# A change to a kernel

A Trainium2 kernel in Tile for eight cores. Each change is traced through the code before it is run; then its result is given, and at the end why.

## The inputs

From the reference program:

~~~python
D_MODEL = 1024
BATCH = 1
SEQ = 2048
DEPTH = 1
N_MIXERS = 4
EPS = 1e-6
D_FF = 4 * D_MODEL
A_CHUNK = 128
A_GROUPS = 8
A_WIDTH = D_MODEL
A_GDIM = A_WIDTH // A_GROUPS
B_WIDTH = D_MODEL
B_KSIZE = 3
C_WINDOWS = (2, 4, 8, 16)
C_GROUPS = len(C_WINDOWS)
C_GDIM = D_MODEL // C_GROUPS
D_HEADS = 16
D_LAT = 128
D_VDIM = D_MODEL // D_HEADS
D_IDX_HEADS = 8
D_IDX_DIM = 64
D_TOPK_MAX = 256
D_QBLOCK = 128
D_SPLITS = (D_HEADS * D_LAT,
            D_HEADS * D_LAT + D_LAT,
            D_HEADS * D_LAT + D_LAT + D_IDX_HEADS * D_IDX_DIM,
            D_HEADS * D_LAT + D_LAT + D_IDX_HEADS * D_IDX_DIM + D_IDX_DIM)
D_IN_COLS = D_SPLITS[-1] + D_IDX_HEADS
kernel_name = "hybrid_interleaved_sgu_conv_pool_dsa"
_drawn_inputs = setup_float32
def setup_float32(seed: int = 0) -> dict:
    key = jax.random.key(0)
    ks = iter(jax.random.split(key, 32))
    nA, nB, nC, nD = _type_counts()
    f32 = jnp.float32
    def nrm(shape, scale):
        return jax.random.normal(next(ks), shape, f32) * scale
    def gain(shape):
        return 1.0 + 0.02 * jax.random.normal(next(ks), shape, f32)
    return {
        "x": jax.random.normal(next(ks), (BATCH, SEQ, D_MODEL), f32),
        "norm_mix_g": gain((DEPTH, D_MODEL)),
        "norm_mlp_g": gain((DEPTH, D_MODEL)),
        "final_g": gain((D_MODEL,)),
        "a_w_in": nrm((nA, D_MODEL, 2 * A_WIDTH), D_MODEL ** -0.5),
        "a_v_g": gain((nA, A_WIDTH)),
        "a_w_s": nrm((nA, A_GROUPS, A_CHUNK, A_CHUNK), A_CHUNK ** -0.5),
        "a_b_s": gain((nA, A_GROUPS, A_CHUNK)),
        "a_w_out": nrm((nA, A_WIDTH, D_MODEL), A_WIDTH ** -0.5),
        "b_w_in": nrm((nB, D_MODEL, 3 * B_WIDTH), D_MODEL ** -0.5),
        "b_conv_w": nrm((nB, B_KSIZE, 1, B_WIDTH), B_KSIZE ** -0.5),
        "b_w_out": nrm((nB, B_WIDTH, D_MODEL), B_WIDTH ** -0.5),
        "c_w_in": nrm((nC, D_MODEL, D_MODEL), D_MODEL ** -0.5),
        "c_w_grp": nrm((nC, C_GROUPS, C_GDIM, C_GDIM), C_GDIM ** -0.5),
        "c_scale": gain((nC, D_MODEL)),
        "d_w_in": nrm((nD, D_MODEL, D_IN_COLS), D_MODEL ** -0.5),
        "d_kv_g": gain((nD, D_LAT)),
        "d_w_uv": nrm((nD, D_HEADS, D_LAT, D_VDIM), D_LAT ** -0.5),
        "d_w_out": nrm((nD, D_HEADS * D_VDIM, D_MODEL), (D_HEADS * D_VDIM) ** -0.5),
        "mlp_w1": nrm((DEPTH, D_MODEL, D_FF), D_MODEL ** -0.5),
        "mlp_w2": nrm((DEPTH, D_FF, D_MODEL), D_FF ** -0.5),
    }
def setup_float32(seed=0):
    import zlib
    import numpy as np
    out = dict(_drawn_inputs(seed))
    spreads = {}
    factors = {'norm_mix_g': 3.306,
     'norm_mlp_g': 12.53,
     'final_g': 9.009,
     'a_v_g': 26.976,
     'a_b_s': 18.958}
    for name, (base, spread) in spreads.items():
        noise = np.random.default_rng([zlib.crc32(name.encode()), seed]).standard_normal(out[name].shape)
        drawn = base * np.exp(spread * noise) if base else spread * noise
        out[name] = __import__('jax').numpy.asarray(drawn.astype(out[name].dtype))
    for name, factor in factors.items():
        out[name] = (out[name] * factor).astype(out[name].dtype)
    return out
def setup_inputs():
    return {k: jnp.asarray(v).astype(jnp.bfloat16) for k, v in setup_float32(0).items()}
~~~

## The kernel

This version passes the check below.

~~~python
from concourse import mybir, bass
from concourse.libnrt import PhysicalAddress, get_dma_mask_from_physical, logical_to_physical_core_id
from concourse.masks import make_identity
BF = mybir.dt.bfloat16
F32 = mybir.dt.float32
ACT = mybir.ActivationFunctionType
ALU = mybir.AluOpType
EPS = 1e-6
ENG = mybir.EngineType
N_ARMS = 128
PIECES = [(0, 64, 2), (64, 32, 4), (96, 32, 4)]
def input_shard_spec():
    return {"x": (None, ("core_a", "core_b", "hbm"), None)}
def kernel(tc, ins, outs):
    nc = tc.nc
    x = ins["x"][0]
    w_in = ins["a_w_in"][0]
    w_s = ins["a_w_s"][0]
    w_out = ins["a_w_out"][0]
    w1 = ins["mlp_w1"][0]
    w2 = ins["mlp_w2"][0]
    out = outs[0][0]
    pid = nc.sync.partition_id()
    with (
        tc.sbuf_pool(name="w", bufs=22) as wp,
        tc.sbuf_pool(name="c", bufs=1) as cp,
        tc.sbuf_pool(name="a", bufs=1) as ap,
        tc.psum_pool(name="ps", bufs=1) as pp,
    ):
        def mm_ps():
            return pp.tile([128, 512], F32, name="mm", tag="bank", bufs=8)
        def tr_ps(n=4):
            return pp.tile([128, n, 128], BF, name="tr", tag="bank", bufs=8)
        small = cp.tile([8, 3, 128], BF, name="small")
        nc.scalar.dma_start(out=small[:, 0, :], in_=ins["norm_mix_g"][0].rearrange("(k p) -> k p", p=128))
        nc.scalar.preload_act_table(ACT.Sqrt)
        w_in_r = w_in.rearrange("(k p) c -> p k c", p=128)
        vblk, ublk, oblk, w1blk, w2blk = [], [], [], [], []
        for b in range(4):
            vblk.append(wp.tile([128, 2, 1024], BF, name="wblk"))
        def load_v(k):
            nc.sync.dma_start(out=vblk[k // 2][:, k % 2, :], in_=w_in_r[:, k, 1024:2048])
        xb = [ap.tile([128, 1024], BF, name=f"xb{t}") for t in range(2)]
        xp = [ap.tile([128, 1024 // H], BF, name=f"xp{p}") for p, (_, _, H) in enumerate(PIECES)]
        fgp = {H: cp.tile([128, 1024 // H], BF, name=f"fgp{H}") for H in (2, 4)}
        ws = cp.tile([128, 8, 128], BF, name="ws")
        vg = cp.tile([128, 1024], BF, name="vg")
        fg = cp.tile([128, 1024], BF, name="fg")
        with tc.manual_schedule(engines={ENG.SP}):
            nc.sync.dma_start(out=xb[0][:], in_=x[0:128, :])
            load_v(0)
            nc.sync.dma_start(out=xb[1][:], in_=x[128:256, :])
            for k in range(1, 8):
                load_v(k)
            for i in range(4):
                t_ = wp.tile([128, 4, 512], BF, name="wblk")
                c, kh = i // 2, i % 2
                nc.sync.dma_start(out=t_[:], in_=w_in_r[:, 4 * kh:4 * kh + 4, c * 512:(c + 1) * 512])
                ublk.append(t_)
                if i == 1:
                    nc.sync.dma_start(out=vg[:], in_=ins["a_v_g"][0].partition_broadcast(128))
            nc.sync.dma_start(out=ws[:], in_=w_s.rearrange("g t s -> t g s"))
            w_out_r = w_out.rearrange("(k p) c -> p k c", p=128)
            for b in range(4):
                t_ = wp.tile([128, 2, 1024], BF, name="wblk")
                nc.sync.dma_start(out=t_[:], in_=w_out_r[:, 2 * b:2 * b + 2, :])
                oblk.append(t_)
            w1_r = w1.rearrange("(k p) c -> p k c", p=128)
            for b in range(16):
                t_ = wp.tile([128, 8, 256], BF, name="wblk")
                nc.sync.dma_start(out=t_[:], in_=w1_r[:, :, b * 256:(b + 1) * 256])
                w1blk.append(t_)
            w2_r = w2.rearrange("(k p) c -> p k c", p=128)
            for b in range(16):
                t_ = wp.tile([128, 2, 1024], BF, name="wblk")
                nc.sync.dma_start(out=t_[:], in_=w2_r[:, 2 * b:2 * b + 2, :])
                w2blk.append(t_)
            nc.sync.dma_start(out=fg[:], in_=ins["final_g"][:].partition_broadcast(128))
            for H, t_ in fgp.items():
                n, w = 128 // H, 1024 // H
                for h in range(H):
                    nc.sync.dma_start(out=t_[n * h:n * h + n, :], in_=ins["final_g"][h * w:(h + 1) * w].partition_broadcast(n))
        warm = cp.tile([128, 512], BF, name="warm")
        nc.vector.memset(warm[:], 0.0)
        ident = cp.tile([128, 128], BF, name="ident")
        make_identity(nc, ident[:])
        triu = cp.tile([128, 128], BF, name="triu")
        nc.gpsimd.memset(triu[:], 1.0)
        nc.gpsimd.affine_select(out=triu[:], in_=triu[:], compare_op=ALU.is_ge, fill=0.0, base=0,
                                pattern=[[1, 128]], channel_multiplier=-1)
        epst = cp.tile([128, 1], F32, name="epst")
        nc.vector.memset(epst[:], EPS)
        pair, pairb = {}, {}
        for H in (2, 4):
            n = 128 // H
            m = cp.tile([128, 128], BF, name=f"pairb{H}")
            nc.gpsimd.tensor_copy(m[:, 0:n], ident[:, 0:n])
            for h in range(1, H):
                nc.gpsimd.tensor_tensor(m[:, 0:n], m[:, 0:n], ident[:, n * h:n * h + n], ALU.add)
            for h in range(1, H):
                nc.gpsimd.tensor_copy(m[:, n * h:n * h + n], m[:, 0:n])
            pairb[H] = m
        pair[4] = cp.tile([128, 128], F32, name="pair4")
        nc.gpsimd.tensor_copy(pair[4][:], pairb[4][:])
        nc.gpsimd.dma_start(out=small[:, 1, :], in_=ins["norm_mlp_g"][0].rearrange("(k p) -> k p", p=128))
        nc.gpsimd.dma_start(out=small[:, 2, :], in_=ins["a_b_s"][0])
        for p, (r0, n, H) in enumerate(PIECES):
            w = 1024 // H
            for h in range(H):
                nc.gpsimd.dma_start(out=xp[p][n * h:n * h + n, :], in_=x[128 + r0:128 + r0 + n, h * w:(h + 1) * w])
        junk = cp.tile([128, 1024], BF, name="junk")
        junkv = cp.tile([128, 512], BF, name="junkv")
        def rstd_of(ms, name, ms2=None):
            r = ap.tile([128, 1], F32, name=name)
            bias = epst
            if ms2 is not None:
                bias = ap.tile([128, 1], F32, name=name + "e")
                nc.vector.tensor_scalar(bias[:], ms, EPS, None, ALU.add)
                ms = ms2
            nc.scalar.activation(r[:], ms, ACT.Sqrt, bias=bias[:])
            nc.vector.reciprocal(r[:], r[:])
            return r
        H = [slice(0, 512), slice(512, 1024)]
        xT = [ap.tile([128, 8, 128], BF, name=f"xT{t}") for t in range(2)]
        usT = [ap.tile([128, 8, 128], BF, name=f"usT{t}") for t in range(2)]
        x1T = ap.tile([128, 8, 2, 128], BF, name="x1T")
        smT = cp.tile([128, 3, 8], F32, name="smT")
        v = [ap.tile([128, 1024], BF, name=f"v{t}", tag=f"p{t}") for t in range(2)]
        vh = [ap.tile([128, 1024], BF, name=f"vh{t}", tag=f"q{t}") for t in range(2)]
        u = [ap.tile([128, 1024], BF, name=f"u{t}") for t in range(2)]
        us = [ap.tile([128, 1024], BF, name=f"us{t}", tag=f"p{t}") for t in range(2)]
        x1 = [ap.tile([128, 1024], F32, name="x10")]
        x1b = [ap.tile([128, 1024], BF, name="x1b0", tag="q0")]
        rstd1, rr2 = [None, None], [None, None]
        order = tc.manual_schedule(engines={ENG.PE, ENG.DVE, ENG.Activation})
        with order:
            wps = mm_ps()
            for _ in range(5):
                nc.tensor.matmul(wps[:], warm[:, 0:128], warm[:], start=True, stop=True)
            def small_T(j0, j1):
                ps = tr_ps(3)
                for j in range(j0, j1):
                    nc.tensor.transpose(ps[:, j, 0:8], small[:, j, :], ident[0:8, 0:8])
                nc.vector.tensor_copy(smT[:, j0:j1, :], ps[:, j0:j1, 0:8])
            def transposes(src):
                out_ = []
                for i in range(2):
                    ps = tr_ps()
                    for k in range(4):
                        nc.tensor.transpose(ps[:, k, :], src[:, (4 * i + k) * 128:(4 * i + k + 1) * 128], ident[:])
                    out_.append(ps)
                return out_
            def do_xT(t):
                ps = transposes(xb[t])
                for ks in (slice(0, 2), slice(2, 4)):
                    nc.vector.tensor_tensor(xT[t][:, ks, :], ps[0][:, ks, :],
                                            smT[:, 0, ks].unsqueeze(2).to_broadcast([128, 2, 128]), ALU.mult)
                for k in range(4, 8):
                    nc.scalar.activation(xT[t][:, k, :], ps[1][:, k - 4, :], ACT.Copy, scale=smT[:, 0, k:k + 1])
            ms1 = [ap.tile([128, 1], F32, name=f"ms1{t}") for t in range(2)]
            def do_ms1(t):
                nc.scalar.activation(junk[:], xb[t][:], ACT.Square, scale=1.0 / 32.0, accum_out=ms1[t][:])
            vps = [[mm_ps() for _ in range(2)] for _ in range(2)]
            def do_v(t, k):
                for c in range(2):
                    nc.tensor.matmul(vps[t][c][:], xT[t][:, k, :], vblk[k // 2][:, k % 2, H[c]], start=k == 0, stop=k == 7)
            do_ms1(0)
            small_T(0, 1)
            do_xT(0)
            do_v(0, 0)
            do_xT(1)
            do_v(0, 1)
            for k in range(2, 8):
                do_v(1, k - 2)
                do_v(0, k)
            do_v(1, 6)
            do_v(1, 7)
            rstd1[0] = rstd_of(ms1[0][:], "rstd10")
            do_ms1(1)
            rstd1[1] = rstd_of(ms1[1][:], "rstd11")
            msv = ap.tile([128, 2, 2], F32, name="msv")
            for t in range(2):
                for c in range(2):
                    nc.scalar.activation(v[t][:, H[c]], vps[t][c][:], ACT.Gelu_apprx_tanh, scale=rstd1[t][:])
                    nc.vector.scalar_tensor_tensor(junkv[:], v[t][:, H[c]], 1.0 / 1024.0, v[t][:, H[c]], ALU.mult,
                                                   ALU.mult, accum_out=msv[:, c, t:t + 1])
            sv = ap.tile([128, 2], F32, name="sv")
            nc.vector.tensor_tensor(sv[:], msv[:, 0, :], msv[:, 1, :], ALU.add)
            nc.scalar.activation(sv[:], sv[:], ACT.Sqrt, bias=epst[:])
            nc.vector.reciprocal(sv[:], sv[:])
            def do_vh(t):
                nc.vector.scalar_tensor_tensor(vh[t][:], v[t][:], sv[:, t:t + 1], vg[:], ALU.mult, ALU.mult)
            def do_u(t, c):
                ps = mm_ps()
                for k in range(8):
                    nc.tensor.matmul(ps[:], xT[t][:, k, :], ublk[2 * c + k // 4][:, k % 4, :], start=k == 0, stop=k == 7)
                nc.scalar.activation(u[t][:, H[c]], ps[:], ACT.Gelu_apprx_tanh, scale=rstd1[t][:])
            def do_s(t):
                sps = [mm_ps(), mm_ps()]
                for g in range(8):
                    nc.tensor.matmul(sps[g // 4][:, (g % 4) * 128:(g % 4 + 1) * 128], wsT[:, g, :],
                                     vh[t][:, g * 128:(g + 1) * 128], start=True, stop=True)
                for g in range(8):
                    gs = slice(g * 128, (g + 1) * 128)
                    nc.vector.scalar_tensor_tensor(us[t][:, gs], sps[g // 4][:, (g % 4) * 128:(g % 4 + 1) * 128],
                                                   smT[:, 2, g:g + 1], u[t][:, gs], ALU.add, ALU.mult)
            def do_usT(t):
                ps = transposes(us[t])
                i = 1 - t
                nc.vector.tensor_copy(usT[t][:, 4 * t:4 * t + 4, :], ps[t][:])
                nc.scalar.copy(usT[t][:, 4 * i:4 * i + 4, :], ps[i][:])
            ms2 = [ap.tile([128, 2], F32, name=f"ms2{t}") for t in range(2)]
            def do_wout(t, c):
                ps = mm_ps()
                for k in range(8):
                    nc.tensor.matmul(ps[:], usT[t][:, k, :], oblk[k // 2][:, k % 2, H[c]], start=k == 0, stop=k == 7)
                nc.vector.tensor_tensor(x1b[t][:, H[c]], ps[:], xb[t][:, H[c]], ALU.add)
                nc.vector.tensor_tensor(x1[t][:, H[c]], ps[:], xb[t][:, H[c]], ALU.add)
                nc.scalar.activation(junk[:, H[c]], x1[t][:, H[c]], ACT.Square, scale=1.0 / 32.0, accum_out=ms2[t][:, c:c + 1])
            x1p = [ap.tile([128, 1024 // H], F32, name=f"x1p{p}") for p, (_, _, H) in enumerate(PIECES)]
            x1pb = [ap.tile([128, 1024 // H], BF, name=f"x1pb{p}") for p, (_, _, H) in enumerate(PIECES)]
            ms2p = ap.tile([128, 3], F32, name="ms2p")
            rr2p = ap.tile([128, 3], F32, name="rr2p")
            def do_wout_p(p):
                r0, n, H = PIECES[p]
                w = 1024 // H
                ps = mm_ps()
                for k in range(8):
                    for h in range(H):
                        nc.tensor.matmul(ps[n * h:n * h + n, 0:w], usT[1][:, k, r0:r0 + n],
                                         oblk[k // 2][:, k % 2, h * w:(h + 1) * w], start=k == 0, stop=k == 7,
                                         tile_position=(0, n * h))
                nc.vector.tensor_tensor(x1pb[p][:], ps[:, 0:w], xp[p][:], ALU.add)
                nc.vector.tensor_tensor(x1p[p][:], ps[:, 0:w], xp[p][:], ALU.add)
                nc.scalar.activation(junk[:, 0:w], x1p[p][:], ACT.Square, scale=1.0 / 32.0, accum_out=ms2p[:, p:p + 1])
            def pair_sum(ps, ms, H, name):
                n = ms.shape[-1]
                hi = ap.tile([128, n], BF, name=name + "h")
                lo = ap.tile([128, n], BF, name=name + "l")
                nc.vector.tensor_copy(hi[:], ms)
                nc.vector.tensor_tensor(lo[:], ms, hi[:], ALU.subtract)
                return lambda: (nc.tensor.matmul(ps, pairb[H][:], hi[:], start=True, stop=False),
                                nc.tensor.matmul(ps, pairb[H][:], lo[:], start=False, stop=True))
            def do_rr2_p(stage):
                if stage == 0:
                    ps = mm_ps()
                    rr2_pair.append(pair_sum(ps[:, 0:1], ms2p[:, 0:1], 2, "rr2a"))
                    rr2_pair.append(pair_sum(ps[:, 1:3], ms2p[:, 1:3], 4, "rr2b"))
                    rr2_pair.append(ps)
                    return
                rr2_pair[0]()
                rr2_pair[1]()
                nc.vector.tensor_scalar(rr2p[:], rr2_pair[2][:, 0:3], EPS, None, ALU.add)
                nc.vector.reciprocal(rr2p[:], rr2p[:])
            rr2_pair = []
            def do_x1T_p():
                todo = []
                for ps_, some in ((tr_ps(), (0,)), (tr_ps(), (1, 2))):
                    i = 0
                    for p in some:
                        for j in range(8 // PIECES[p][2]):
                            nc.tensor.transpose(ps_[:, i + j, :], x1pb[p][:, j * 128:(j + 1) * 128], ident[:])
                        todo.append((p, ps_, i))
                        i += 8 // PIECES[p][2]
                for p, ps_, i in todo:
                    r0, n, H = PIECES[p]
                    J = 8 // H
                    src = ps_[:, i:i + J, :].rearrange("c j (h n) -> c h j n", h=H)
                    dst = x1T[:, :, 1, r0:r0 + n].rearrange("c (h j) n -> c h j n", h=H)
                    g = smT[:, 1, :].rearrange("c (h j) -> c h j", h=H)
                    nc.vector.tensor_tensor(dst, src, g.unsqueeze(3).to_broadcast([128, H, J, n]), ALU.mult)
            def do_rr2(t):
                r = ap.tile([128, 1], F32, name=f"rr2{t}")
                nc.vector.scalar_tensor_tensor(r[:], ms2[t][:, 0:1], EPS, ms2[t][:, 1:2], ALU.add, ALU.add)
                nc.vector.reciprocal(r[:], r[:])
                rr2[t] = r
            def do_x1T(t):
                ps = transposes(x1b[t])
                for k in range(4):
                    nc.scalar.activation(x1T[:, k, t, :], ps[0][:, k, :], ACT.Copy, scale=smT[:, 1, k:k + 1])
                nc.vector.tensor_tensor(x1T[:, 4:8, t, :], ps[1][:],
                                        smT[:, 1, 4:8].unsqueeze(2).to_broadcast([128, 4, 128]), ALU.mult)
            do_u(0, 0)
            do_u(1, 0)
            do_vh(0)
            do_u(0, 1)
            small_T(1, 3)
            wsT_ps = tr_ps(8)
            for g in range(8):
                nc.tensor.transpose(wsT_ps[:, g, :], ws[:, g, :], ident[:])
            wsT = cp.tile([128, 8, 128], BF, name="wsT")
            nc.vector.tensor_tensor(wsT[:], wsT_ps[:], triu[:].unsqueeze(1).to_broadcast([128, 8, 128]), ALU.mult)
            do_vh(1)
            do_s(0)
            do_u(1, 1)
            do_usT(0)
            do_s(1)
            do_wout(0, 0)
            do_usT(1)
            do_wout(0, 1)
            do_wout_p(0)
            do_rr2(0)
            do_x1T(0)
            do_wout_p(1)
            do_wout_p(2)
            aT = ap.tile([128, 32, 2, 128], BF, name="aT")
            aps = {}
            def up(b, t):
                if b not in aps:
                    aps[b] = mm_ps()
                for j in range(2):
                    for k in range(8):
                        w = w1blk[b][:, k, j * 128:(j + 1) * 128]
                        if t is None:
                            nc.tensor.matmul(aps[b][:, j * 256:(j + 1) * 256], w,
                                             x1T[:, k, :, :].rearrange("p a b -> p (a b)"), start=k == 0, stop=k == 7)
                        else:
                            o = j * 256 + t * 128
                            nc.tensor.matmul(aps[b][:, o:o + 128], w, x1T[:, k, t, :], start=k == 0, stop=k == 7)
            def sq(b):
                rl = ap.tile([128, 512], BF, name="rl", bufs=3)
                nc.scalar.activation(rl[:], aps[b][:], ACT.Relu)
                nc.vector.tensor_tensor(aT[:, 2 * b:2 * b + 2, :, :].rearrange("p j t n -> p (j t n)"), rl[:], rl[:], ALU.mult)
            up(0, 0)
            up(1, 0)
            do_x1T_p()
            do_rr2_p(0)
            up(2, 0)
            up(3, 0)
            for b in range(4):
                up(b, 1)
                sq(b)
            do_rr2_p(1)
            for b in range(4, 16):
                up(b, None)
                sq(b)
            nc.scalar.preload_act_table(ACT.Sqrt)
            ev = ap.tile([128, 8, 1024], BF, name="every")
            evp = [ap.tile([128, 8, 1024 // H], BF, name=f"everyp{p}") for p, (_, _, H) in enumerate(PIECES[:2])]
            evl = ap.tile([128, 2, 1024], BF, name="everyl")
            minel = ap.tile([128, 256], BF, name="minel")
            x2 = ap.tile([128, 1024], F32, name="x2")
            xg = ap.tile([128, 1024], F32, name="xg")
            ms3 = ap.tile([128, 2], F32, name="ms3")
            ms3p = ap.tile([128, 3, 2], F32, name="ms3p")
            r3p = ap.tile([128, 3], F32, name="r3p")
            def send(cc, parts, sem, lands):
                for arm in tc.SwitchCoreId([ENG.Pool], n=N_ARMS):
                    node, rank = arm.node_id_4, arm.logical % 8
                    if rank == 0:
                        cc.wait_entry_barrier(synchronizes=lands)
                        total = 0
                        for r in range(1, 8):
                            src = logical_to_physical_core_id(arm.logical + r, node)
                            total += len(parts) * get_dma_mask_from_physical(src, arm.pa.phys).bit_count()
                        cc.wait_inc(sem, total, acquire=lands)
                    else:
                        dst = logical_to_physical_core_id(arm.logical - rank, node)
                        pa = PhysicalAddress.from_phys(dst, node_id=node)
                        for dst_of, src_ap in parts:
                            cc.remote_dma(dst_of(rank), src_ap, remote_sem=sem, pid=pa.pnc, routing_id=pa.rid,
                                          dma_engine_mask=get_dma_mask_from_physical(arm.pa.phys, dst))
            out_t = out.rearrange("(r t p) f -> t p r f", t=2, p=128)
            out_r = out.rearrange("(r t) f -> t r f", r=8)
            def down_p(p, c, nch, k0, k1, ps):
                r0, n, H = PIECES[p]
                w = 1024 // H
                cw = w // nch
                for k in range(k0, k1):
                    for h in range(H):
                        nc.tensor.matmul(ps[n * h:n * h + n, 0:cw], aT[:, k, 1, r0:r0 + n],
                                         w2blk[k // 2][:, k % 2, h * w + c * cw:h * w + c * cw + cw],
                                         start=k == 0, stop=k == 31, tile_position=(0, n * h))
            def evac_p(p, c, nch, ps):
                cw = 1024 // PIECES[p][2] // nch
                cs = slice(c * cw, c * cw + cw)
                o = 512 * (p % 2)
                x2p, xgp = x2[:, o:o + 512], xg[:, o:o + 512]
                nc.vector.scalar_tensor_tensor(x2p[:, cs], ps[:, 0:cw], rr2p[:, p:p + 1], x1p[p][:, cs], ALU.mult, ALU.add)
                nc.scalar.activation(junk[:, cs], x2p[:, cs], ACT.Square, scale=1.0 / 32.0, accum_out=ms3p[:, p, c:c + 1])
                nc.vector.tensor_tensor(xgp[:, cs], x2p[:, cs], fgp[PIECES[p][2]][:, cs], ALU.mult)
            def norm_p(p, nch):
                r0, n, H = PIECES[p]
                w = 1024 // H
                if p < 2:
                    sums[p][1]()
                    ps = sums[p][0]
                else:
                    ps = mm_ps()
                    nc.tensor.matmul(ps[:, 0:1], pair[H][:], ms3p[:, p, 0:1], start=True, stop=True)
                r = r3p[:, p:p + 1]
                nc.scalar.activation(r, ps[:, 0:1], ACT.Sqrt, bias=epst[:])
                nc.vector.reciprocal(r, r)
                xgp = xg[:, 512 * (p % 2):512 * (p % 2) + w]
                m = evp[p][:, 0, :] if p < 2 else minel[:]
                nc.scalar.activation(m[:, 0:w // 2], xgp[:, 0:w // 2], ACT.Copy, scale=r)
                nc.vector.tensor_scalar(m[:, w // 2:w], xgp[:, w // 2:w], r, None, ALU.mult)
            def store_p(p, engines):
                r0, n, H = PIECES[p]
                w = 1024 // H
                for h in range(H):
                    e, c = engines[h % len(engines)]
                    e.dma_start(out=out_r[128 + r0:128 + r0 + n, :, h * w:(h + 1) * w], in_=evp[p][n * h:n * h + n, :, :], cond=c)
            on_sp = (nc.sync, pid == 0)
            pid_act = nc.scalar.partition_id()
            on_act = (nc.scalar, pid_act == 0)
            with tc.collective(replica_groups=[list(range(8))], shared_outs=[t[:, 1:8, :] for t in [ev] + evp] + [evl[:]], sems=4) as cc:
                yps = [mm_ps(), mm_ps()]
                for k in range(32):
                    for c in range(2):
                        nc.tensor.matmul(yps[c][:], aT[:, k, 0, :], w2blk[k // 2][:, k % 2, H[c]], start=k == 0, stop=k == 31)
                for c in range(2):
                    ps = yps[c]
                    nc.vector.scalar_tensor_tensor(x2[:, H[c]], ps[:], rr2[0][:], x1[0][:, H[c]], ALU.mult, ALU.add)
                    nc.scalar.activation(junk[:, H[c]], x2[:, H[c]], ACT.Square, scale=1.0 / 32.0, accum_out=ms3[:, c:c + 1])
                    nc.vector.tensor_tensor(xg[:, H[c]], x2[:, H[c]], fg[:, H[c]], ALU.mult)
                r3 = rstd_of(ms3[:, 0:1], "rstd3", ms3[:, 1:2])
                nc.scalar.activation(ev[:, 0, H[0]], xg[:, H[0]], ACT.Copy, scale=r3[:])
                nc.vector.tensor_scalar(ev[:, 0, H[1]], xg[:, H[1]], r3[:], None, ALU.mult)
                send(cc, [(lambda r: ev[:, r, :], ev[:, 0, :])], cc.sems[0], [ev[:, 1:8, :]])
                nc.sync.dma_start(out=out_t[0], in_=ev[:], cond=pid == 0)
                def finish_p(p, nch, engines):
                    norm_p(p, nch)
                    if p < 2:
                        send(cc, [(lambda r: evp[p][:, r, :], evp[p][:, 0, :])], cc.sems[1 + p], [evp[p][:, 1:8, :]])
                        store_p(p, engines)
                        return
                    send(cc, [(lambda r, h=h: evl[32 * (r % 4):32 * (r % 4) + 32, r // 4, 256 * h:256 * h + 256], minel[32 * h:32 * h + 32, :])
                              for h in range(4)], cc.sems[1 + p], [evl[:]])
                    out_l = out.rearrange("(j i t) f -> j i t f", j=2, i=4)
                    nc.scalar.dma_start(out=out_l[0, 0, 224:256, :].rearrange("n (h w) -> h n w", h=4), in_=minel[:], cond=pid_act == 0)
                    nc.sync.dma_start(out=out_l[0, 1:4, 224:256, :], in_=evl[32:128, 0, :], cond=pid == 0)
                    nc.scalar.dma_start(out=out_l[1, :, 224:256, :], in_=evl[:, 1, :], cond=pid_act == 0)
                NCH = [2, 1, 1]
                sums = {}
                for p in range(3):
                    for c in range(NCH[p]):
                        ps = mm_ps()
                        down_p(p, c, NCH[p], 0, 18, ps)
                        if p and c == 0:
                            finish_p(p - 1, NCH[p - 1], [on_sp])
                        down_p(p, c, NCH[p], 18, 32, ps)
                        evac_p(p, c, NCH[p], ps)
                    if p < 2:
                        if NCH[p] == 2:
                            nc.vector.tensor_tensor(ms3p[:, p, 0:1], ms3p[:, p, 0:1], ms3p[:, p, 1:2], ALU.add)
                        ps = mm_ps()
                        sums[p] = (ps, pair_sum(ps[:, 0:1], ms3p[:, p, 0:1], PIECES[p][2], f"ms3{p}"))
                finish_p(2, NCH[2], [on_sp, on_act, on_sp, on_sp])
~~~

## The check

Each version is built for the chip and then run in the instruction-level simulator with its race detector on. The run must end, and the outputs must be finite and agree with the reference within bounds. A version can fail by a data race, a semaphore race, a deadlock, NaN or inf, wrong values, a read of memory that it has not written, or a refusal by the build. The simulator fills memory that was never written with NaN and refuses most reads of bytes that still belong to an earlier tile. Tile gives a tile its slot at its first write; tiles of one tag take their slots in the order in which the code first writes them, while other ready work may be reordered; a deadlock over slots is found when the kernel is built.

## Change 1, to the kernel above

~~~diff
--- before.py
+++ after.py
@@ -42,10 +42,10 @@
             nc.sync.dma_start(out=vblk[k // 2][:, k % 2, :], in_=w_in_r[:, k, 1024:2048])
         xb = [ap.tile([128, 1024], BF, name=f"xb{t}") for t in range(2)]
         xp = [ap.tile([128, 1024 // H], BF, name=f"xp{p}") for p, (_, _, H) in enumerate(PIECES)]
-        fgp = {H: cp.tile([128, 1024 // H], BF, name=f"fgp{H}") for H in (2, 4)}
-        ws = cp.tile([128, 8, 128], BF, name="ws")
-        vg = cp.tile([128, 1024], BF, name="vg")
-        fg = cp.tile([128, 1024], BF, name="fg")
+        fgp = {}
+        ws = cp.tile([128, 8, 128], BF, name="ws", tag="ws")
+        wsT = cp.tile([128, 8, 128], BF, name="wsT")
+        vg = cp.tile([128, 1024], BF, name="vg", tag="g")
         with tc.manual_schedule(engines={ENG.SP}):
             nc.sync.dma_start(out=xb[0][:], in_=x[0:128, :])
             load_v(0)
@@ -75,6 +75,9 @@
                 t_ = wp.tile([128, 2, 1024], BF, name="wblk")
                 nc.sync.dma_start(out=t_[:], in_=w2_r[:, 2 * b:2 * b + 2, :])
                 w2blk.append(t_)
+            fg = cp.tile([128, 1024], BF, name="fg", tag="g")
+            fgp[2] = cp.tile([128, 512], BF, name="fgp2", tag="ws")
+            fgp[4] = cp.tile([128, 256], BF, name="fgp4")
             nc.sync.dma_start(out=fg[:], in_=ins["final_g"][:].partition_broadcast(128))
             for H, t_ in fgp.items():
                 n, w = 128 // H, 1024 // H
@@ -123,11 +126,11 @@
         H = [slice(0, 512), slice(512, 1024)]
         xT = [ap.tile([128, 8, 128], BF, name=f"xT{t}") for t in range(2)]
         usT = [ap.tile([128, 8, 128], BF, name=f"usT{t}") for t in range(2)]
-        x1T = ap.tile([128, 8, 2, 128], BF, name="x1T")
+        x1T = ap.tile([128, 8, 2, 128], BF, name="x1T", tag="x1T")
         smT = cp.tile([128, 3, 8], F32, name="smT")
         v = [ap.tile([128, 1024], BF, name=f"v{t}", tag=f"p{t}") for t in range(2)]
         vh = [ap.tile([128, 1024], BF, name=f"vh{t}", tag=f"q{t}") for t in range(2)]
-        u = [ap.tile([128, 1024], BF, name=f"u{t}") for t in range(2)]
+        u = [ap.tile([128, 1024], BF, name=f"u{t}", tag=f"u{t}") for t in range(2)]
         us = [ap.tile([128, 1024], BF, name=f"us{t}", tag=f"p{t}") for t in range(2)]
         x1 = [ap.tile([128, 1024], F32, name="x10")]
         x1b = [ap.tile([128, 1024], BF, name="x1b0", tag="q0")]
@@ -250,9 +253,12 @@
                     return
                 rr2_pair[0]()
                 rr2_pair[1]()
-                nc.vector.tensor_scalar(rr2p[:], rr2_pair[2][:, 0:3], EPS, None, ALU.add)
-                nc.vector.reciprocal(rr2p[:], rr2p[:])
+                nc.vector.tensor_scalar(inv_rr2[:], rr2_pair[2][:, 0:3], EPS, None, ALU.add)
+                nc.vector.reciprocal(rr2p[:], inv_rr2[:])
+                nc.vector.tensor_scalar(rr2s[:], rr2p[:, 2:3], 1.0 / 32.0, None, ALU.mult)
             rr2_pair = []
+            inv_rr2 = ap.tile([128, 3], F32, name="inv_rr2")
+            rr2s = ap.tile([128, 1], F32, name="rr2s")
             def do_x1T_p():
                 todo = []
                 for ps_, some in ((tr_ps(), (0,)), (tr_ps(), (1, 2))):
@@ -288,7 +294,6 @@
             wsT_ps = tr_ps(8)
             for g in range(8):
                 nc.tensor.transpose(wsT_ps[:, g, :], ws[:, g, :], ident[:])
-            wsT = cp.tile([128, 8, 128], BF, name="wsT")
             nc.vector.tensor_tensor(wsT[:], wsT_ps[:], triu[:].unsqueeze(1).to_broadcast([128, 8, 128]), ALU.mult)
             do_vh(1)
             do_s(0)
@@ -337,9 +342,9 @@
             nc.scalar.preload_act_table(ACT.Sqrt)
             ev = ap.tile([128, 8, 1024], BF, name="every")
             evp = [ap.tile([128, 8, 1024 // H], BF, name=f"everyp{p}") for p, (_, _, H) in enumerate(PIECES[:2])]
-            evl = ap.tile([128, 2, 1024], BF, name="everyl")
+            evl = ap.tile([32, 7, 1024], BF, name="everyl")
             minel = ap.tile([128, 256], BF, name="minel")
-            x2 = ap.tile([128, 1024], F32, name="x2")
+            x2 = ap.tile([128, 1024], F32, name="x2", tag="x1T")
             xg = ap.tile([128, 1024], F32, name="xg")
             ms3 = ap.tile([128, 2], F32, name="ms3")
             ms3p = ap.tile([128, 3, 2], F32, name="ms3p")
@@ -370,7 +375,17 @@
                     for h in range(H):
                         nc.tensor.matmul(ps[n * h:n * h + n, 0:cw], aT[:, k, 1, r0:r0 + n],
                                          w2blk[k // 2][:, k % 2, h * w + c * cw:h * w + c * cw + cw],
-                                         start=k == 0, stop=k == 31, tile_position=(0, n * h))
+                                         start=k == 0 and p < 2, stop=k == 31, tile_position=(0, n * h))
+            xs = ap.tile([128, 256], F32, name="xs", tag="u0")
+            xs2 = ap.tile([128, 2, 256], BF, name="xs2", tag="u1")
+            xs_hi, xs_lo = xs2[:, 0, :], xs2[:, 1, :]
+            def make_xs():
+                nc.vector.tensor_scalar(xs[:], x1p[2][:], inv_rr2[:, 2:3], None, ALU.mult)
+                nc.vector.tensor_copy(xs_hi, xs[:])
+                nc.vector.tensor_tensor(xs_lo, xs[:], xs_hi, ALU.subtract)
+            def evac_last(ps):
+                nc.scalar.activation(junk[:, 0:256], ps[:, 0:256], ACT.Square, scale=rr2s[:], accum_out=ms3p[:, 2, 0:1])
+                nc.vector.scalar_tensor_tensor(xg[:, 0:256], ps[:, 0:256], rr2p[:, 2:3], fgp[4][:], ALU.mult, ALU.mult)
             def evac_p(p, c, nch, ps):
                 cw = 1024 // PIECES[p][2] // nch
                 cs = slice(c * cw, c * cw + cw)
@@ -382,17 +397,22 @@
             def norm_p(p, nch):
                 r0, n, H = PIECES[p]
                 w = 1024 // H
-                if p < 2:
-                    sums[p][1]()
-                    ps = sums[p][0]
-                else:
+                if p == 2:
                     ps = mm_ps()
                     nc.tensor.matmul(ps[:, 0:1], pair[H][:], ms3p[:, p, 0:1], start=True, stop=True)
+                    r = r3p[:, p:p + 1]
+                    nc.scalar.activation(r, ps[:, 0:1], ACT.Sqrt, bias=epst[:])
+                    nc.vector.reciprocal(r, r)
+                    nc.scalar.activation(minel[:, 0:80], xg[:, 0:80], ACT.Copy, scale=r)
+                    nc.vector.tensor_scalar(minel[:, 80:256], xg[:, 80:256], r, None, ALU.mult)
+                    return
+                sums[p][1]()
+                ps = sums[p][0]
                 r = r3p[:, p:p + 1]
                 nc.scalar.activation(r, ps[:, 0:1], ACT.Sqrt, bias=epst[:])
                 nc.vector.reciprocal(r, r)
                 xgp = xg[:, 512 * (p % 2):512 * (p % 2) + w]
-                m = evp[p][:, 0, :] if p < 2 else minel[:]
+                m = evp[p][:, 0, :]
                 nc.scalar.activation(m[:, 0:w // 2], xgp[:, 0:w // 2], ACT.Copy, scale=r)
                 nc.vector.tensor_scalar(m[:, w // 2:w], xgp[:, w // 2:w], r, None, ALU.mult)
             def store_p(p, engines):
@@ -425,22 +445,28 @@
                         send(cc, [(lambda r: evp[p][:, r, :], evp[p][:, 0, :])], cc.sems[1 + p], [evp[p][:, 1:8, :]])
                         store_p(p, engines)
                         return
-                    send(cc, [(lambda r, h=h: evl[32 * (r % 4):32 * (r % 4) + 32, r // 4, 256 * h:256 * h + 256], minel[32 * h:32 * h + 32, :])
+                    send(cc, [(lambda r, h=h: evl[:, r - 1, 256 * h:256 * h + 256], minel[32 * h:32 * h + 32, :])
                               for h in range(4)], cc.sems[1 + p], [evl[:]])
-                    out_l = out.rearrange("(j i t) f -> j i t f", j=2, i=4)
-                    nc.scalar.dma_start(out=out_l[0, 0, 224:256, :].rearrange("n (h w) -> h n w", h=4), in_=minel[:], cond=pid_act == 0)
-                    nc.sync.dma_start(out=out_l[0, 1:4, 224:256, :], in_=evl[32:128, 0, :], cond=pid == 0)
-                    nc.scalar.dma_start(out=out_l[1, :, 224:256, :], in_=evl[:, 1, :], cond=pid_act == 0)
+                    out_l = out_r[224:256]
+                    nc.scalar.dma_start(out=out_l[:, 0, :].rearrange("n (h w) -> h n w", h=4), in_=minel[:], cond=pid_act == 0)
+                    nc.sync.dma_start(out=out_l[:, 1:8, :], in_=evl[:], cond=pid == 0)
                 NCH = [2, 1, 1]
+                make_xs()
                 sums = {}
                 for p in range(3):
                     for c in range(NCH[p]):
                         ps = mm_ps()
+                        if p == 2:
+                            nc.tensor.matmul(ps[:, 0:256], ident[:], xs_hi, start=True, stop=False)
+                            nc.tensor.matmul(ps[:, 0:256], ident[:], xs_lo, start=False, stop=False)
                         down_p(p, c, NCH[p], 0, 18, ps)
                         if p and c == 0:
                             finish_p(p - 1, NCH[p - 1], [on_sp])
                         down_p(p, c, NCH[p], 18, 32, ps)
-                        evac_p(p, c, NCH[p], ps)
+                        if p == 2:
+                            evac_last(ps)
+                        else:
+                            evac_p(p, c, NCH[p], ps)
                     if p < 2:
                         if NCH[p] == 2:
                             nc.vector.tensor_tensor(ms3p[:, p, 0:1], ms3p[:, p, 0:1], ms3p[:, p, 1:2], ALU.add)
~~~

### Trace

1. Hunks in order.
- (a) `fgp` becomes an empty dict. `ws` gets tag "ws" and `vg` tag "g", and the `wsT` tile() call moves up.
- (b) After the `w2blk` loop: `fg` on tag "g", `fgp[2]` on "ws", `fgp[4]` alone. All are in `cp`, bufs=1.
- (c) `x1T` gets tag "x1T"; `u` gets tags u0 and u1.
- (d) `do_rr2_p`: new `inv_rr2` and `rr2s`; `rr2p` is now their reciprocal. The old `wsT` line goes.
- (e) `evl` becomes [32,7,1024]; `x2` takes tag "x1T".
- (f) `down_p`: `start=k == 0 and p < 2`. New `xs` (u0), `xs2` (u1), `make_xs`, `evac_last`.
- (g) `norm_p` has its own branch for p == 2.
- (h) The last send and its stores change. Two identity matmuls open the PSUM group of p == 2.

2. Shared slots "g" and "ws". Could SP block on a slot that only later work frees?
- `fg` is first written after all 44 `wblk` loads. It needs `vg` released, and the last reader of `vg` is `do_vh(1)`.
- `fgp[2]` needs `ws` released by the eight transposes into `wsT_ps`.
- `do_vh(1)` needs v and sv; the transposes need `ws` and `ident`. Neither needs anything behind `fg` on SP.
- The `wblk` loads: tile 43 (`w2blk[15]`) takes the slot of tile 21 (`w1blk[9]`), freed by `up(9, None)`. That needs loads 12 to 21 and x1T, all earlier.
- `fg` and `fgp` are first read in the collective, after `up(15)`. The waits run one way only.
- In the code the readers of `vg` come after the write of `fg`. The release depends on all accessors of a tile, so the write waits for them. Sizes: `fgp[2]` is 1024 B in a 2048 B slot, `fg` 2048 in 2048. No cycle.

3. Tags x1T, u0, u1.
- `x2` is first written by the evacuation of `yps`. The last reads of `x1T` are PE's `up(15, None)`, ahead of the `yps` matmuls on PE. Both are 4096 B.
- `xs` (256 fp32, 1024 B) and `xs2` (2·256 bf16, 1024 B) follow `u[0]` and `u[1]`, last read in `do_s(0)` and `do_s(1)`. `make_xs` is far later on DVE.
- `xs_hi` and `xs_lo` are views of `xs2` taken before its first write; the first access is the copy in `make_xs`. Closed.

4. Space. `evl` grows from 4096 to 14336 B per partition, so the sum is needed.
- `wp`: 22·4096 = 90112.
- `cp`: small 768; ws, wsT, g 6144; fgp4 512; warm 1024; ident and triu 512; pairb 512; pair4 512; junk 2048; junkv 1024; smT 96; epst 32 padded. Sum 13184.
- `ap`: xb 4096, xp 2048, xT 4096, usT 4096, x1T 4096, p 4096, q 4096, u 4096, x10 4096, x1p 4096, x1pb 2048. Sum 40960.
- Then aT 16384, rl 3072, ev 16384, evp 12288, evl 14336, minel 512, xg 4096. Sum 108032.
- About 26 small tiles at 32 B: 832.
- Total 90112 + 13184 + 108032 + 832 = 212160. The Trainium skill's SBUF page gives 224 − 16 = about 208 KiB usable. The sum fits with about 700 bytes spare. The skill says "≈", so a thin risk stays.

5. Algebra of the last piece. Before: x2 = ps·rr2 + x1p.
- Now `inv_rr2` = ms + EPS and `rr2p` = 1/inv_rr2. The bank holds x1p·inv_rr2 + down, and times rr2 this is x2.
- `rr2s` = rr2/32 as Square's scale gives (x2/32)², the same mean square as before. `xg` = ps·rr2·fgp[4], as before.
- `xs` split into hi and lo bf16 keeps about 16 bits. Is anything lost beyond that? The final output is bf16, so no.
- `rr2p` columns 0 and 1 still serve `evac_p`. `inv_rr2` and `rr2s` are bound before `do_rr2_p(1)` runs.

6. PSUM group of p == 2. Does the identity matmul cover what follows?
- First: `ident[:]` by `xs_hi`, start=True, 128 partitions, columns 0:256. It clears the bits in all four quadrants of the bank, then sets them on 0:256.
- Second: `xs_lo`, start False, adds.
- `down_p(2, 0, 1, ...)`: n=32, H=4, w=cw=256. k=0, h=0 writes ps[0:32,0:256] with start False, so it adds; h=3 writes ps[96:128]; k=17 is the same in the middle; k=31 has stop True in each quadrant.
- PSUM page of the Trainium skill: without `first_mm` a matmul accumulates where the bit is set, and all these bits are set. K is 128 throughout, so there is one row tile only and no row-tile collision.
- For p < 2, start stays `k == 0`. Layout: x1p[2] row 32h+n, column j is token 96+n, feature 256h+j, the same as the matmul output. The identity keeps the rows. Closed.
- The first half (k 0–17) is interrupted by `finish_p(1)`, whose matmul goes to the bank of `sums[1]`, a different live tile. The group is not disturbed.

7. Ordering on engines. PE needs `xs_hi` before piece 2. `make_xs` sits on DVE after the `yps` evacuation and reads `x1p[2]` (written in `do_wout_p(2)`) and `inv_rr2` (`do_rr2_p(1)`). DVE does not wait for piece 2 there, so there is no cycle. The number of bank tiles and the order of their first writes are unchanged.

8. `evac_last` reads the bank on ACT and then on DVE.
- Tile serialises same-bank accesses of two engines, so no collision. DVE's instruction has one PSUM tensor input and `fgp[4]` in SBUF, which is legal.
- `xg[:, 0:256]` was last read by `norm_p(0)`; Tile tracks that write after read. `ms3p[:, 2, 0:1]` is written by the accumulator before `norm_p(2)` reads it.
- `minel` 0:80 by ACT and 80:256 by DVE cover all 256 columns.

9. The send.
- For r=1, `evl[:, 0, ...]`; r=4 index 3; r=7 index 6, the last of 7. Columns 256h for h=0..3 fill 1024. Source `minel[32h:32h+32,:]` is 32×256, as is the destination.
- Each sender has its own index, so no two remote writes overlap. There are still four parts, so `total` matches the increments. `lands` is `[evl[:]]`, also in `shared_outs`.
- `evl` has its own tag, so no earlier tile's bytes lie beneath a remote write.

10. The stores. `out_r[224:256]` is [32,8,1024] with row r·256+224+n. `out_l[:, 0, :]` in the h n w view is 4×32×256, 32768 elements like `minel`. `out_l[:, 1:8, :]` against `evl[:]` is 32×7×1024 on both sides, and slot r−1 meets r. The dropped ACT store's rows 4–7 are inside `1:8`. The SP store follows the Pool wait through `acquire=lands`.

11. No fault was found. The riskiest new access is the start=False accumulation of `down_p(2)` onto the identity matmul's bank, closed by `start=True, stop=False` over all 128 partitions and columns 0:256. What is left is the SBUF total, about 0.7 KiB below the limit by step 4. The forecast is a pass.

Verdict before the run: it passes the check (chance of passing: 87 in 100).

### Result

The version passed the check.

## Why change 1 passed

A near version deadlocked:

~~~text
concourse.bass_interp.DeadlockException: Deadlock detected!
Tile wblk_183 (needed by I-184, InstDMACopy from kernel.py::71) is waiting for a slot of tag 'wblk' (without tag= or offset=, a tile's tag is its name) of pool 'w' (bufs=21); all of that tag's slots are held by wblk_140, wblk_142, wblk_145, wblk_147, wblk_149, wblk_151, wblk_153, wblk_155, wblk_157, wblk_159, wblk_161, wblk_163, wblk_165, wblk_167, wblk_169, wblk_171, wblk_173, wblk_175, wblk_177, wblk_179, wblk_181.
If the tiles on a line above must be live at the same time, raise bufs= for their tag or give some of them another tag.
[cut]
~~~

From that version to this one (the hunks that bear on the fault; 8 others are left out):

~~~diff
--- before.py
+++ after.py
@@ -23,5 +23,5 @@
     pid = nc.sync.partition_id()
     with (
-        tc.sbuf_pool(name="w", bufs=21) as wp,
+        tc.sbuf_pool(name="w", bufs=22) as wp,
         tc.sbuf_pool(name="c", bufs=1) as cp,
         tc.sbuf_pool(name="a", bufs=1) as ap,
@@ -45,5 +45,5 @@
         fgp = {}
         ws = cp.tile([128, 8, 128], BF, name="ws", tag="ws")
-        wsT = cp.tile([128, 8, 128], BF, name="wsT", tag="wsT")
+        wsT = cp.tile([128, 8, 128], BF, name="wsT")
         vg = cp.tile([128, 1024], BF, name="vg", tag="g")
         with tc.manual_schedule(engines={ENG.SP}):
@@ -78,5 +78,5 @@
             fg = cp.tile([128, 1024], BF, name="fg", tag="g")
             fgp[2] = cp.tile([128, 512], BF, name="fgp2", tag="ws")
-            fgp[4] = cp.tile([128, 256], BF, name="fgp4", tag="wsT")
+            fgp[4] = cp.tile([128, 256], BF, name="fgp4")
             nc.sync.dma_start(out=fg[:], in_=ins["final_g"][:].partition_broadcast(128))
             for H, t_ in fgp.items():
~~~

The fragile place is slot sharing between SP's late loads and early tiles. The check states the deciding rule: tiles of one tag are first written in code order.

In the near version `wsT` and `fgp[4]` shared tag "wsT" with one slot. The code writes `fgp[4]`, in the SP block, before the `nc.vector.tensor_tensor(wsT[:], ...)`. So `fgp[4]` had to come first, and it stays live until its last reader, in the collective. `do_s(0)` needs `wsT`, and `do_u(1, 1)` stands behind `do_s(0)` on PE, so `ublk[2]` and `ublk[3]` were never freed.

That fits the message. Its 21 holders are most likely those two, four `oblk` and `w1blk[0]` to `w1blk[14]`; `wblk_183` would be `w1blk[15]`, and SP never reaches `fgp[4]`. The message names no "wsT" in the printed part. By the code, 22 slots alone would leave the cycle in place (not run).

Here `name="wsT"` and `name="fgp4"` carry separate default tags. The sharing that remains runs in the right direction: `ws` is written before `fgp[2]`, and `vg` before `fg`, and both early tiles are last read by work that needs nothing from the late loads.

On a chip. No chip run of this version is shown, and a pass in the simulator leaves that open.

The trace in hindsight. The forecast was right. Step 2 decided it: it found no early work waiting on the late `fg` and `fgp[2]` loads. It did not state the first-write order that makes the sharing legal, and step 11 named the PSUM accumulation as the riskiest access instead.

Step 1(d) is false in "their reciprocal": `rr2p` is the reciprocal of `inv_rr2` alone, and `rr2s` is column 2 of `rr2p` divided by 32. Step 2 is false in "all 44 `wblk` loads": there are 44 tiles but 48 loads, since the four `vblk` tiles take eight. Step 10 is false in "follows the Pool wait": `cc.wait_inc` executes no wait on Pool by default; the store's own read of `evl` waits for the count.

The byte sum of step 4 recounts to 212160, and the build settles its doubt about space.

To carry over. When a late load is given the slot of an early tile, check that the code first writes the early tile before the late one; otherwise the early tile waits for the late tile's last reader, and a queue that depends on it can close a cycle.
